# A change to a kernel

A Trainium2 kernel in raw Bass. Each change is traced through the code before it is run; then its result is given, and at the end why.

## The inputs

From the reference program:

~~~python
D_MODEL = 1024
BATCH = 1
SEQ = 256
DEPTH = 2
GRID_W = 64
CTX_LEN = 256
CONV_CH = 256
CONV_WIDTH = 31
NAT_HEADS = 4
NAT_HEAD_DIM = 64
NAT_W = NAT_HEADS * NAT_HEAD_DIM
NAT_KH = 8
NAT_KW = 16
FNET_GROUPS = 4
FNET_GROUP_DIM = 64
FNET_W = FNET_GROUPS * FNET_GROUP_DIM
GQA_Q_HEADS = 8
GQA_KV_HEADS = 2
GQA_HEAD_DIM = 64
GQA_Q_W = GQA_Q_HEADS * GQA_HEAD_DIM
GQA_KV_W = GQA_KV_HEADS * GQA_HEAD_DIM
GQA_WINDOW = 128
GQA_BLOCK = 128
ROPE_BASE = 10000.0
PEER_HEADS = 8
PEER_N_KEYS = 128
PEER_N_EXPERTS = PEER_N_KEYS * PEER_N_KEYS
PEER_TOPK = 16
PEER_D_KEY = 256
PEER_CHUNK = 128
N_BRANCH = 4
LN_EPS = 1e-5
NEG_INF = -1e30
DEEPNORM_ALPHA = (2 * DEPTH) ** 0.25
DEEPNORM_BETA = (8 * DEPTH) ** -0.25
IN_SIZES = (2 * CONV_CH, NAT_W, NAT_W, NAT_W, FNET_W, GQA_Q_W, GQA_KV_W, GQA_KV_W, N_BRANCH * D_MODEL)
IN_TOTAL = sum(IN_SIZES)
kernel_name = "hybrid_parallel_branch_peer_diffusion_block"
_drawn_inputs = setup_inputs
def setup_inputs(seed: int = 0) -> dict:
    key = jax.random.key(seed)
    ks = jax.random.split(key, 28)
    f32 = jnp.float32
    D = D_MODEL
    L = DEPTH
    def nrm(k, shape, s):
        return jax.random.normal(k, shape, f32) * s
    return {
        "x": nrm(ks[0], (BATCH, SEQ, D), 1.0),
        "c": nrm(ks[1], (BATCH, D), 1.0),
        "ctx": nrm(ks[2], (BATCH, CTX_LEN, D), 1.0),
        "c_ctx": nrm(ks[3], (D,), 1.0),
        "w_ada": nrm(ks[4], (L, D, 6 * D), D ** -0.5),
        "b_ada": nrm(ks[5], (L, 6 * D), 0.01),
        "w_in": nrm(ks[6], (L, D, IN_TOTAL), D ** -0.5),
        "b_in": nrm(ks[7], (L, IN_TOTAL), 0.01),
        "conv_w": nrm(ks[8], (L, CONV_WIDTH, CONV_CH), CONV_WIDTH ** -0.5),
        "conv_b": nrm(ks[9], (L, CONV_CH), 0.01),
        "conv_ln_g": 1.0 + nrm(ks[10], (L, CONV_CH), 0.1),
        "conv_ln_b": nrm(ks[11], (L, CONV_CH), 0.01),
        "nat_rpb": nrm(ks[12], (L, NAT_HEADS, 2 * NAT_KH - 1, 2 * NAT_KW - 1), 0.1),
        "gqa_sink": nrm(ks[13], (L, GQA_Q_HEADS), 1.0),
        "w_branch_a": nrm(ks[14], (L, CONV_CH, D), CONV_CH ** -0.5),
        "w_branch_b": nrm(ks[15], (L, NAT_W, D), NAT_W ** -0.5),
        "w_branch_c": nrm(ks[16], (L, FNET_W, D), FNET_W ** -0.5),
        "w_branch_d": nrm(ks[17], (L, GQA_Q_W, D), GQA_Q_W ** -0.5),
        "w_out": nrm(ks[18], (L, D, D), D ** -0.5 * DEEPNORM_BETA),
        "ln1_g": 1.0 + nrm(ks[19], (L, D), 0.1),
        "ln1_b": nrm(ks[20], (L, D), 0.01),
        "peer_wq": nrm(ks[21], (L, D, PEER_HEADS * PEER_D_KEY), D ** -0.5),
        "peer_k1": nrm(ks[22], (L, PEER_HEADS, PEER_N_KEYS, PEER_D_KEY // 2), (PEER_D_KEY // 2) ** -0.5),
        "peer_k2": nrm(ks[23], (L, PEER_HEADS, PEER_N_KEYS, PEER_D_KEY // 2), (PEER_D_KEY // 2) ** -0.5),
        "peer_u": nrm(ks[24], (L, PEER_N_EXPERTS, D), D ** -0.5),
        "peer_v": nrm(ks[25], (L, PEER_N_EXPERTS, D), DEEPNORM_BETA),
        "ln2_g": 1.0 + nrm(ks[26], (L, D), 0.1),
        "ln2_b": nrm(ks[27], (L, D), 0.01),
    }
def setup_inputs(seed=0):
    import zlib
    import numpy as np
    out = dict(_drawn_inputs(seed))
    spreads = {}
    factors = {'b_in': 4.754,
     'conv_b': 16.24,
     'conv_ln_b': 22.208,
     'nat_rpb': 5.342,
     'gqa_sink': 8.0,
     'ln2_b': 2.857}
    for name, (base, spread) in spreads.items():
        noise = np.random.default_rng([zlib.crc32(name.encode()), seed]).standard_normal(out[name].shape)
        drawn = base * np.exp(spread * noise) if base else spread * noise
        out[name] = __import__('jax').numpy.asarray(drawn.astype(out[name].dtype))
    for name, factor in factors.items():
        out[name] = (out[name] * factor).astype(out[name].dtype)
    return out
~~~

## The kernel

This version passes the check below. Parts that the changes do not touch are left out, as marked.

~~~python
import concourse.bass as bass
from concourse import mybir
from contextlib import ExitStack
F32 = mybir.dt.float32
BF16 = mybir.dt.bfloat16
U32 = mybir.dt.uint32
ALU = mybir.AluOpType
ACT = mybir.ActivationFunctionType
AX = mybir.AxisListType.X
D = 1024
P = 128
TOK = 256
TT = TOK // P
KD = D // P
DEPTH = 2
GRID_W = 64
ROWS = TOK // GRID_W
TAPS = 31
DH = 64
NAT_H, GQA_H = 4, 8
RPB_W = 31
NAT_DR = 15
NB = 4
KEPT = 3
HEADS, TOPK, NKEY = 8, 16, 128
SEG = 2 * HEADS
PAIR_B, PAIR_C = TOPK, TOPK + 7 * 8
PAIRS = PAIR_C + 8
LN_EPS = 1e-5
ALPHA = (2 * DEPTH) ** 0.25
SCALE = DH ** -0.5
LOWEST = -3.0e38
# ... lines 33 to 45 stand in the diff
SLOT = GATE_B
WAVE = TT * 2 * TOK + 2 * P + P + 2 * TOK
ADA = 8
ROW_TILES = [(0, i) for i in range(ADA, 24)] + [(1, i) for i in range(24)]
# ... lines 50 to 57 stand in the diff
    def __init__(self, layer, stream, f, front, early, apart):
        self.l, self.s, self.f, self.front, self.early, self.apart = layer, stream, f, front, early, apart
UNITS_CV = [("T", 0, 0, ("cv", 0)), ("T", 0, 1, ("cv", 1)), ("T", 1, 0, ("cv", 2)), ("T", 1, 1, ("cv", 3))]
UNITS_Q = [("T", 2, 0, ("nq", 0)), ("T", 2, 1, ("nq", 1))]
UNITS_K = [("T", 3, 0, ("nk", 0)), ("T", 3, 1, ("nk", 1))]
UNITS_V = [("N", 4, 0, 0), ("N", 4, 0, 1)]
UNITS_F = [("N", 5, 1, 0), ("N", 5, 1, 1)]
UNITS_GQ = [("Q", 6, 0, ("gq", 0)), ("Q", 6, 1, ("gq", 1)), ("Q", 7, 0, ("gq", 2)), ("Q", 7, 1, ("gq", 3))]
UNITS_GKV = [("T", 8, 0, ("gk", 0)), ("V", 8, 1, 0), ("V", 8, 1, 1)]
ALL_UNITS = UNITS_CV + UNITS_Q + UNITS_K + UNITS_V + UNITS_F + UNITS_GQ + UNITS_GKV
KV_UNITS = UNITS_K + UNITS_V + UNITS_GKV
REST_UNITS = UNITS_CV + UNITS_Q + UNITS_F + UNITS_GQ
KV0 = Front(0, 1, KV_UNITS, False)
FL0 = Front(0, 0, ALL_UNITS, True)
# ... lines 72 to 78 stand in the diff
OF = {LAT0: BL0, CTX0: BC0, LAT1: BL1}
BESIDE = {FC0: BL0, FL1: BC0}
VECTOR_TAPS = (FL0, FC0, FL1,)
ORDER = [LAT0, CTX0, LAT1]
SLACK = 2 * GRP
SCRIPT = [("ada", 0, 0, 4), ("norm", KV0), ("ada", 0, 4, 8), ("norm", FL0), ("front", KV0), ("front", FL0),
          ("back", BL0),
          ("norm", FC0), ("front", FC0), ("back", BC0),
          ("after", 0, 0, SLACK), ("residual", LAT0, 0), ("after", 0, 1, SLACK), ("residual", LAT0, 1),
          ("norm", FL1), ("front", FL1), ("early", BL1),
          ("after", 1, 0, SLACK), ("residual", CTX0, 0), ("norm", KV1A), ("front", KV1A), ("part", BL1),
          ("after", 1, 1, 0), ("residual", CTX0, 1),
          ("norm", KV1B), ("front", KV1B), ("back", BL1),
          ("after", 2, 0, SLACK), ("residual", LAT1, 0), ("after", 2, 1, 0), ("residual", LAT1, 1)]
SHARE = {"ada": 1.0, "ln": 1.5, "unit": 0.9, "fft": 0.9, "rope": 1.2, "job": 2.0, "conv": 1.3, "gate": 1.1, "out": 0.9,
         "sum": 1.5, "rows": 2.5, "wq": 0.95, "sel": 2.5, "res": 2.0,
         "late": 2.4, "cut": 0.8, "part": 1.2}
TILE_READY = "tile ready"
LATE = 8
BEHIND = 4
X_BANKS = {("front", "unit"): (0, 1, 4, 5), ("front", "sel"): (0, 1, 4, 5),
           ("back", "out"): (0, 1, 4, 5)}
class Weave:
    def __init__(self):
        self.seen, self.ready, self.done, self.limit = [], 0, 0, TT * P
        self.stage, self.stages = None, []
    def token(self, experts):
        self.stages.append(self.stage)
        next(experts)
        self.done += 1
    def run(self, parts, experts, tile_ready=None):
        credit = 0.0
        for what, *args in SCRIPT:
            if what == "after":
                turn, tile, slack = args
                while self.done < turn * TOK + (tile + 1) * P + slack:
                    assert self.done < min(self.ready, self.limit)
                    self.token(experts)
                continue
            for step in parts[what](*args):
                self.seen.append(step)
                self.stage = (what, step)
                if step == TILE_READY:
                    self.ready += P
                    if tile_ready:
                        tile_ready()
                    continue
                room = min(self.ready, self.limit)
                credit = credit + SHARE[step] if self.done < room else 0.0
                while credit >= 1.0 and self.done < room:
                    self.token(experts)
                    credit -= 1.0
            if what == "residual":
                self.limit += P
            self.stage = None
class Chain:
    def __init__(self, eng, sem):
        self.eng, self.sem, self.n = eng, sem, 0
    def add(self, ins):
        self.n += 1
        ins.then_inc(self.sem, 1)
# ... lines 140 to 170 left out
def front_counts(r):
    act = sum(u[0] in "TQ" for u in r.units)
    n = dict(xnT=r.nt, u_ready=r.nt, unit=len(r.units), unit_act=act, unit_dve=len(r.units) - act)
    if r.own:
        n["unit"] += 6
# ... lines 176 to 180 left out
def build(nc, x, ctx, ccols, cols_c, w_ada, w_rows, w_in, w_gate, w_out, w_q, w_key, b_in, nat_bias, gqa_sink, peer_uv0, peer_uv1,
          ident_c, wave_c, band_c, iota_c, strip_c, out):
    es = ExitStack()
    with es:
# ... lines 185 to 188 left out
        def part(of, at, shape, dt=F32):
# ... lines 190 to 197 left out
            elif len(shape) == 3:
                v = v.rearrange("p (a b c) -> p a b c", a=shape[0], b=shape[1])
            return v
        ring = sb("ring", [P, SLOTS, 2 * D])
        silu_c = part(ring[:, 1, :], 0, [KD, 32])
# ... lines 203 to 205 left out
        W = sb("W", [P, NW, SLOT])
# ... lines 207 to 301 left out
        junk = ring[:, SLOTS - 2, :].rearrange("p (h d) -> p h d", h=2)
        crow = ring[:, SLOTS - 1, :].rearrange("p (s d) -> p s d", s=2)
# ... lines 304 to 323 left out
        w_land = [sem(f"weights_landed{k}") for k in range(NW)]
# ... lines 325 to 340 left out
        class At:
            def __init__(self, base):
                self.base = base
            def __getitem__(self, n):
                return stage[n]
            def at(self, n, v):
                return v + self.base.get(n, 0)
        at_of = {}
        reached = {}
        for what, *args in SCRIPT:
# ... lines 351 to 357 left out
            if what == "front":
                adds = front_counts(key)
            elif what == "back":
# ... lines 361 to 365 left out
        expert_land = [sem(f"expert_rows_landed{k}") for k in range(SLOTS)]
        dotted = sem("half_rows_dotted")
        summed = sem("halves_summed")
        weighed = sem("groups_weighed")
        xr_land = [sem("x_rows_landed0"), sem("x_rows_landed1")]
        xb_s = sem("x_broadcast")
        gelu_s = sem("gelu_done")
        w_s = sem("expert_weights_ready")
        y_out = sem("sums_copied")
        out_s = sem("out_written")
        kept_s = [sem("even_gates_kept"), sem("odd_gates_kept")]
        block = es.enter_context(nc.Block())
        woven = {}
        def token(g, k):
            return g // NR * P + k * NR + g % NR
        def slot_of(q, n):
            whole = q * TOK + n
            return whole % SLOTS, 16 * (whole // SLOTS + 1)
        def mod_count(l, part_):
            return (1, 2)[part_] if l == 0 else 3
        def row_banks(f, tt):
            return (4, 4, 4) if f == LAT1 and tt == 0 else (2, 4, 2)
        def y_of(f, tt):
            return ysb[:, :] if tt == 0 else scratch[:, 1, :] if f == CTX0 else y_second
        def s_of(s, n, e):
            return bank((6 if s == 0 and n % 2 else 2) + e)
        def exp_of(s, n):
            if s:
                return part(scr, n % 3 * 2 * TOK, [2, TOK])
            return part(scr, n % 3 * D, [2, 2 * TOK]) if n % 3 < 2 else part(ysb, 0, [2, 2 * TOK])
        def late_exps(g):
            return part(mix, 14 * TOK, [8, P]) if g == 2 else part(scr, g * D, [8, P])
        def first_part(n):
            br, c, qt = JOBS[n]
            return yb[:, (2, 6)[br] + c, qt * P:(qt + 1) * P]
        def group_out(g):
            at = (2, 6, 8)[g]
            return yb[:, at:at + 2, :].rearrange("p c t -> p (c t)")
        def x_plan(stages):
            banks, used = [], {}
            for n in range(len(ORDER) * TOK):
                own = X_BANKS.get(stages[n], (0, 1)) if n < 2 * TOK else (2, 3) if n >= 2 * TOK + P and n % 2 else (0, 1)
                for h in range(2):
                    b = min(own, key=lambda k: used.get(k, -1)) if len(own) > 2 else own[h]
                    used[b] = len(banks)
                    banks.append(b)
            return banks
        def x_ahead(stages, n):
            return len(X_BANKS.get(stages[n], (0, 1))) - 2 if n + 1 < 2 * TOK and stages[n] == stages[n + 1] else 0
        def gate_order(b):
            return BY_SWEEP if b is BC0 else BY_TILE
        def gate_turn(b, n):
            return n + (b is BC0 and n >= AMID)
        def gate_bank(b, n, c0, c1):
            return bank(2 + gate_turn(b, n) % 4, c0, c1)
        conv_bank = 2 + AMID % 4
        def unit_bank(n, c1=TOK):
            return bank(2 + n % 2, 0, c1)
        def out_bank(m):
            return bank(m % (4 if m < KD else 2), 0, P)
        def query_pass(b):
            return 16 * (apart_turn(b) + 1)
# ... lines 428 to 434 stand in the diff
        def _(sp):
            read_by, rows_asked = [], [0]
            def wtile(reader, value, *srcs):
                n = len(read_by)
                if n >= NW:
                    sp.wait_ge(*read_by[n - NW])
                read_by.append((reader, value))
                at = 0
                for src in srcs:
                    width = src.shape[-1]
                    sp.dma_start(W[:, n % NW, at:at + width], src).then_inc(w_land[n % NW], 16)
                    at += width
                return n % NW
            def rtile():
                n = rows_asked[0]
                if n == len(ROW_TILES):
                    return
                rows_asked[0] += 1
                if n >= ROW_SLOTS:
                    sp.wait_ge(row_done, n - ROW_SLOTS + 1)
                sp.dma_start(ring[:, ROW_AT + n % ROW_SLOTS, :], w_rows[n]).then_inc(row_land[n % ROW_SLOTS], 16)
            def layer_rows(l):
                sp.dma_start(brow[:, 0:4 * P], b_in[l, C_NV * P:C_GQ * P].partition_broadcast(P)).then_inc(lrow_s, 16)
                sp.dma_start(brow[:, 4 * P:5 * P],
                             b_in[l, C_GV * P:C_GATE * P].partition_broadcast(P)).then_inc(lrow_s, 16)
                sp.dma_start(sink[:, :], gqa_sink[l].partition_broadcast(P)).then_inc(lrow_s, 16)
            def ada(l, lo, hi):
                for i in range(lo, hi):
                    wtile(ada_p, i + 1, w_ada[i])
                    if l == 0 and i == 2:
                        sp.dma_start(X[:, 1], ctx[0].rearrange("(t p) d -> p t d", p=P)).then_inc(x_land[1], 16)
                    if l == 0 and i == 7:
                        layer_rows(0)
                        sp.dma_start(X[:, 0], x[0].rearrange("(t p) d -> p t d", p=P)).then_inc(x_land[0], 16)
                        for dst, src in [(band[:, :, :], band_c), (iota[:, :], iota_c)]:
                            sp.dma_start(dst, src).then_inc(consts, 16)
                        sp.dma_start(bias[:, :, :, :], nat_bias[0]).then_inc(bias_s, 16)
            def norm(r):
                pass
            def front(r):
                a = at_of["front", r]
# ... lines 476 to 487 stand in the diff
                    wave_slot[r] = len(read_by) % NW
                    if r.s == 0:
                        wtile(a["roped"], a.at("roped", 1), wave_c)
                    else:
                        wtile(a["unit"], a.at("unit", len(r.units) + 6), wave_c)
            def query_weights(b):
                if b is BL0:
                    sp.wait_ge(row_done, len(ROW_TILES))
                else:
                    sp.wait_ge(weighed, ORDER.index(b.f) * NG)
                for t in range(QUERY_SLOTS):
                    sp.dma_start(ring[:, query_slot(b, t), :], w_q[b.l, t]).then_inc(query_land[t], 16)
            def back(b):
                a, l = at_of["back", b], b.l
                if b.early:
                    for k in range(2):
                        sp.wait_ge(kept_s[k], 8 * KD)
                    query_weights(b)
                if b.early:
                    for j in range(KD):
                        merge_slot[j] = wtile(a["merged"], a.at("merged", 2 * j + 2), kept_gates[j],
                                              w_gate[l, j, :, TILE + 2 * P:GATE_A],
                                              w_gate[l, j, :, GATE_A + TILE + 2 * P:GATE_A + GATE_B])
                if not b.early:
                    for n, (j, g) in enumerate(gate_order(b)):
                        if n % 2 == 0:
                            tile_of = w_gate[l, j, :, GATE_A:GATE_A + GATE_B] if g else w_gate[l, j, :, 0:GATE_A]
                            wtile(a["gate"], a.at("gate", n + 2), tile_of)
                            if b is BL0:
                                for _ in range(1 if not g else 3 if j == 0 else 2):
                                    rtile()
                for t in range(4 * TT if b.apart else 4):
                    wtile(a["wo"], a.at("wo", 2 * t + 2), w_out[l, t % 4])
                    if b is BL0:
                        rtile()
                assert rows_asked[0] == len(ROW_TILES)
                if b.apart:
                    wtile(a["sc_ps"], a.at("sc_ps", 16), w_key[l])
                    if not b.early:
                        query_weights(b)
                    return
                for t in range(8):
                    wtile(a["wo"], a.at("wo", KD + 2 * t + 2), w_q[l, t])
                    if t == 2:
                        sp.wait_ge(a["xnT"], a.at("xnT", TT))
                        sp.dma_start(scr, w_key[l]).then_inc(a["kT_land"], 16)
            def early(b):
                a, before = at_of["early", b], at_of["back", BC0]
                sp.wait_ge(before["sel_s"], before.at("sel_s", 2 * TT))
                sp.dma_start(bias[:, :, :, :], nat_bias[1]).then_inc(bias_s, 16)
                for j in range(KD):
                    wtile(a["gate"], a.at("gate", 4 * j + 2), w_gate[b.l, j, :, 0:TILE + 2 * P])
                    wtile(a["gate"], a.at("gate", 4 * j + 4), w_gate[b.l, j, :, GATE_A:GATE_A + TILE + 2 * P])
            def part_(b):
                pass
            def residual(f, tt):
                if f == LAT1:
                    a = at_of["residual", f]
                    sp.wait_ge(a["x_new"], a.at("x_new", tt + 1))
                    sp.dma_start(out[0, tt * P:(tt + 1) * P], X[:, 0, tt, :]).then_inc(out_s, 16)
            for dst, src in [(cc[:, :, :], ccols), (ident[:, :], ident_c), (cols[:, :, :], cols_c), (strips[:, :], strip_c)]:
                sp.dma_start(dst, src).then_inc(first, 16)
            parts = dict(ada=ada, norm=norm, front=front, early=early, part=part_, back=back, residual=residual)
# ... lines 551 to 555 left out
        def _(pool):
# ... lines 557 to 568 left out
            def norm(r):
                for tt in r.tiles:
                    yield "ln"
            def front(r):
                for tt in r.tiles:
                    yield "ln"
                for n in range(len(r.units)):
                    for half in range(2):
                        yield "unit"
# ... lines 578 to 580 left out
                if r.own:
# ... lines 582 to 640 left out
            def ask(n):
# ... lines 642 to 650 left out
                if whole >= SLOTS:
                    pool.wait_ge(weighed, (whole - SLOTS) // GRP + 1)
                t = token(n // GRP, n % GRP)
                slot, _ = slot_of(q, n)
                if b.apart and SLOTS - QUERY_SLOTS <= n < SLOTS:
                    pool.wait_ge(a["wo"], a.at("wo", TT * KD + 16 + 2 * (n - SLOTS + QUERY_SLOTS) + 2))
                pool.indirect_dma_start(ring[:, slot, :], None, (peer_uv0, peer_uv1)[b.l],
                                        bass.IndirectOffsetOnAxis(eT[:, f % 2, t:t + 1], 0)).then_inc(expert_land[slot], 16)
            def ask_ahead():
                while asked[0] < min(weave.done + 1 + LEAD, weave.ready):
                    ask(asked[0])
                    asked[0] += 1
            def experts():
                while True:
                    ask_ahead()
                    yield
            weave.run(dict(ada=ada, norm=norm, front=front, early=early, part=part_, back=back, residual=residual), experts(), ask_ahead)
        @block.tensor
        def _(pe):
            T = nc.tensor
            tiles, landed = [0], [0] * NW
            def arrived(transfers=1):
                n = tiles[0]
                tiles[0] += 1
                landed[n % NW] += 16 * transfers
                pe.wait_ge(w_land[n % NW], landed[n % NW])
                return n % NW
            def ada_product(l, i, pb):
                s_ = arrived()
                if i >= 2:
                    pe.wait_ge(ada_c, i - 1)
                for k in range(KD):
                    last = T.matmul(PS[32 * (k % 4):32 * (k % 4) + 32, pb * 512:pb * 512 + 2 * P], silu_c[:, k, :],
                                    W[:, s_, k * 2 * P:(k + 1) * 2 * P], start=(k < 4), stop=(k >= 4))
                last.then_inc(ada_p, 1)
            def ada_turn(l, i, cb):
                pe.wait_ge(ada_c, i + 1)
                for c in range(2):
                    last = T.matmul(bank(cb, 4 * i + 2 * c, 4 * i + 2 * c + 2), stage_c[:, i % 2, c * P:(c + 1) * P],
                                    strips[:, :], start=True, stop=True)
                last.then_inc(ada_t, 1)
            def ada(l, lo, hi):
                for i in range(lo, hi):
                    ada_product(l, i, 2 + i % 2)
                    if i > lo:
                        ada_turn(l, i - 1, 4)
                    if i == hi - 1:
                        ada_turn(l, i, 4)
                    yield "ada"
            def norm(r):
                for tt in r.tiles:
                    yield "ln"
            def transposes(a, normed, tiles=tuple(range(TT)), at=(2, 4)):
                for n, tt in enumerate(tiles):
                    pe.wait_ge(normed["xn"], normed.at("xn", n + 1))
                    for k in range(KD):
                        last = T.transpose(bank(at[tt] + k // 4, (k % 4) * P, (k % 4 + 1) * P),
                                           scratch[:, tt, k * P:(k + 1) * P], ident[:, :])
                    last.then_inc(a["xnT"], 1)
                    yield "ln"
            def row(at, col):
                for k in range(KD):
                    last = T.matmul(bank(at + k // 4, (k % 4) * P, (k % 4 + 1) * P),
                                    col[:, k:k + 1].to_broadcast([P, P]), ident[:, :], start=True, stop=True)
                return last
# ... lines 716 to 722 stand in the diff
                if r is KV0:
                    pe.wait_ge(mod_s, 1)
                if r is KV1B:
                    norm_rows_made(1, (2, 6))
                if r is FL0:
                    for tt in r.tiles:
                        yield "ln"
                else:
                    yield from transposes(a, at_of["norm", r], r.tiles)
                pe.wait_ge(a["u_ready"], a.at("u_ready", r.nt))
                kinds = [u[0] in "TQ" for u in r.units]
                slot = None
                def evacuated(m):
                    if kinds[m]:
                        pe.wait_ge(a["unit_act"], a.at("unit_act", sum(kinds[:m + 1])))
# ... lines 738 to 747 stand in the diff
                        wk = W[:, slot, k * 2 * P:(k + 1) * 2 * P]
                        go = dict(start=(k == 0), stop=(k == KD - 1))
                        if kind in "TQ":
                            last = T.matmul(unit_bank(n, r.nt * P), wk[:, blk * P:(blk + 1) * P], u_[:, k, r.cols], **go)
                        elif kind == "N":
                            last = T.matmul(unit_bank(n), u_[:, k, dst * P:(dst + 1) * P], wk, **go)
                        else:
                            last = T.matmul(unit_bank(n, P), u_[:, k, dst * P:(dst + 1) * P], wk[:, P:2 * P], **go)
                        if k == KD // 2 - 1:
                            yield "unit"
                    last.then_inc(a["unit"], 1)
                    if r is KV0 and n == 0:
                        for _ in transposes(at_of["front", FL0], at_of["norm", FL0], FL0.tiles, (6, 0)):
                            pass
                    yield "unit"
                na, nu = sum(kinds), len(r.units)
                pe.wait_ge(a["unit_dve"], a.at("unit_dve", nu - na))
                pe.wait_ge(a["unit_act"], a.at("unit_act", na))
                if r in BESIDE:
                    b = at_of["back", BESIDE[r]]
                    pe.wait_ge(b["sel"], b.at("sel", TT))
                    T.transpose(bank(3, 0, P), isel_s[:, 0, :], ident[:, :])
                    T.transpose(bank(3, P, 2 * P), ts[:, :, :].rearrange("p h k -> p (h k)"), ident[:, :])\
                        .then_inc(b["selT"], 1)
                    pe.wait_ge(b["sel_s"], b.at("sel_s", 2 * TT))
                    yield "sel"
                    yield TILE_READY
                if not r.own:
                    return
                assert arrived() == wave_slot[r]
                x_back(4, 5)
                dft, dftg, rot, _ = waves(r)
                for q in range(4):
                    cs, ct = q // 2, q % 2
                    for tt in range(TT):
                        last = T.matmul(bank(2 + q, 0, TOK), nvf[r.s][:, tt, 2 * P + ct * P:2 * P + (ct + 1) * P],
                                        dft[:, tt, cs, :], start=(tt == 0), stop=(tt == TT - 1))
                    last.then_inc(a["unit"], 1)
                    if q % 2:
                        yield "fft"
                pe.wait_ge(a["unit_act"], a.at("unit_act", na + 4))
                for ct in range(2):
                    for cs in range(2):
                        last = T.matmul(bank(2 + ct, 0, TOK), dftg[:, cs, :], fs[:, cs, ct, :],
                                        start=(cs == 0), stop=(cs == 1))
                    last.then_inc(a["unit"], 1)
                yield "fft"
                pe.wait_ge(a["unit_act"], a.at("unit_act", na + 6))
                if r.s == 0:
                    for q in range(5):
                        last = T.matmul(PS[:, 2 * 512 + q * TOK:2 * 512 + (q + 1) * TOK], rot, gqk[:, q, :],
                                        start=True, stop=True)
                    last.then_inc(a["ropemm"], 1)
                    if r is FL0:
                        conv_mean(at_of["back", BL0], 1)
                    yield "rope"
                    if r is FL0:
                        conv_variance(at_of["back", BL0], 1)
                    pe.wait_ge(a["roped"], a.at("roped", 1))
                    yield "rope"
# ... lines 808 to 822 left out
            def gate_half(b, slot, n, k0=0, k1=KD):
                wg = W[:, slot, 0:TILE].rearrange("p (k b n) -> p k b n", k=KD, b=2)
                for k in range(k0, k1):
                    T.matmul(gate_bank(b, n, 0, TOK), wg[:, k, n % 2, :], uT[:, k, :], start=(k == 0), stop=(k == KD - 1))
            def gates(b, a, slot):
                for n, (j, g) in enumerate(gate_order(b)):
                    if n and n % 2 == 0:
                        slot = arrived()
# ... lines 831 to 837 left out
                    elif gate_turn(b, n) >= 4:
                        before = gate_turn(b, n) - 4
                        pe.wait_ge(a["merged"], a.at("merged", before + (before < AMID or b is not BC0)))
                    if n >= 2:
                        gate_half(b, slot, n, 0, KD // 2)
                    yield "gate"
                    if n >= 2:
                        gate_half(b, slot, n, KD // 2, KD)
# ... lines 846 to 850 left out
                    for k in range(YB_TILES[g]):
                        last = T.matmul(gate_bank(b, n, TOK, 2 * TOK), W[:, slot, w0 + k * P:w0 + (k + 1) * P],
# ... lines 853 to 855 left out
            def early(b):
# ... lines 857 to 859 left out
                for n in range(4 * KD):
                    g = n % 4
                    if g % 2 == 0:
                        slot = arrived()
# ... lines 864 to 867 left out
                    wg = W[:, slot, 0:TILE].rearrange("p (k b n) -> p k b n", k=KD, b=2)
# ... lines 869 to 873 left out
                    if g % 2 == 0:
                        for k in range(2):
                            last = T.matmul(bank(2 + n % 4, TOK, 2 * TOK), W[:, slot, TILE + k * P:TILE + (k + 1) * P],
# ... lines 877 to 881 left out
            def merge(a):
                for j in range(KD):
                    slot = arrived(3)
                    for m, (at, kt) in enumerate(((2, 2), (6, 4))):
# ... lines 886 to 888 left out
                        for k in range(kt):
                            w0 = KEPT * TOK + (2 * m + k) * P
                            last = T.matmul(bank(2 + n % 4, TOK, 2 * TOK), W[:, slot, w0:w0 + P], yb[:, at + k, :],
# ... lines 892 to 898 left out
            def apart(b, a):
                l = b.l
                base = TT * KD
                slot = None
                for m in range(base):
                    tt, n = m // KD, m % KD
                    if n % 2 == 0:
                        slot = arrived()
                    if m >= 4 and m != KD:
                        pe.wait_ge(a["wo_s"], a.at("wo_s", m - (3 if m < KD else 1)))
                    for k in range(KD):
                        last = T.matmul(out_bank(m), W[:, slot, k * 2 * P + n % 2 * P:k * 2 * P + (n % 2 + 1) * P],
# ... lines 911 to 922 left out
                keys = part(W[:, arrived(), :], 0, [SEG, NKEY])
                def unit(tt, u):
# ... lines 925 to 929 left out
                    for k in range(KD):
                        w0 = k * 2 * P + u % 2 * P
                        last = T.matmul(bank(2 + u % 2, 0, P), ring[:, query_slot(b, u // 2), w0:w0 + P], uT[:, k, tt * P:(tt + 1) * P],
# ... lines 933 to 954 left out
                for u in range(16):
                    unit(0, u)
# ... lines 957 to 966 left out
                for u in range(16 - BEHIND):
                    unit(1, u)
# ... lines 969 to 980 left out
                for q in range(LATE):
                    u = 16 - BEHIND + q
                    if u < 16:
                        unit(1, u)
# ... lines 985 to 1006 left out
            def back(b):
# ... lines 1008 to 1057 left out
                for n in range(0 if b.early else len(JOBS) + 3):
# ... lines 1059 to 1063 left out
                    if not b.early and 0 <= ahead < 2:
                        if not ahead:
                            begun.append(arrived())
# ... lines 1067 to 1083 left out
                slot = None
                for n in range(KD):
                    if n % 2 == 0:
                        slot = arrived()
                    if n >= 2:
                        pe.wait_ge(a["wo_s"], a.at("wo_s", n - 1))
                    for k in range(KD):
                        last = T.matmul(unit_bank(n), W[:, slot, k * 2 * P + n % 2 * P:k * 2 * P + (n % 2 + 1) * P],
# ... lines 1092 to 1118 left out
                for u in range(21):
                    if u < 16:
                        if u % 2 == 0:
                            slot = arrived()
# ... lines 1123 to 1126 left out
                        for k in range(KD):
                            last = T.matmul(bank(2 + u % 2, 0, TOK),
                                            W[:, slot, k * 2 * P + u % 2 * P:k * 2 * P + (u % 2 + 1) * P], uT[:, k, :],
# ... lines 1130 to 1161 left out
            def part_(b):
                a = at_of["part", b]
                x_back(4, 5)
                for n, (br, c, qt) in enumerate(JOBS):
# ... lines 1166 to 1168 left out
                    for e, r_ in enumerate(halves()):
                        q_ = of_q[r_, c, qt * P:(qt + 1) * P]
                        own, ctx_ = (nkb_l[r_, c, :], nkb_c[r_, c, 0:P]) if br == 0 else (gqk[r_, 4, :], gkc[r_, 0:P])
                        T.matmul(bank(2 + e, 0, TOK), q_, own, start=True, stop=True)
# ... lines 1173 to 1269 left out
            def experts():
                for q, f in enumerate(ORDER):
                    b = OF[f]
                    a = at_of["back", b]
                    def weigh(g):
# ... lines 1275 to 1278 left out
                        for h in range(2):
                            for k in range(GRP):
                                slot, _ = slot_of(q, g * GRP + k)
                                last = T.matmul(PS[k * NR:(k + 1) * NR, (6 + h) * 512:(7 + h) * 512],
                                                zcol[:, g % 2, k, NR - 1 - at:2 * NR - 1 - at],
                                                ring[:, slot, D + h * 512:D + (h + 1) * 512],
# ... lines 1285 to 1310 left out
            woven["pe"].run(dict(ada=ada, norm=norm, front=front, early=early, part=part_, back=back, residual=residual), experts())
        @block.scalar
        def _(act):
# ... lines 1314 to 1334 left out
            def norm(r):
                for tt in r.tiles:
# ... lines 1337 to 1339 left out
            def spread(a, n, tiles, t0=0):
                act.wait_ge(a["stat"], a.at("stat", n + 1))
                A(sd[:, t0:t0 + tiles], mv[:, t0:t0 + tiles, 1:2].rearrange("p t a -> p (t a)"), ACT.Sqrt, bias=eps[:, 0:1])\
                    .then_inc(a["std"], 1)
            def modulate(a, l, s, u_, shift, scale, tiles=tuple(range(TT))):
# ... lines 1345 to 1347 left out
                for n, tt in enumerate(tiles):
# ... lines 1349 to 1356 left out
            def front(r):
                a, l, s = at_of["front", r], r.l, r.s
                if r is KV1B:
                    act.wait_ge(weighed, 2 * NG)
                    norm_rows_kept(1, (2, 6))
                if r is FL0:
                    for tt in r.tiles:
                        yield "ln"
                else:
                    yield from modulate(a, l, s, uK if r is KV0 else uT, 0, 8, r.tiles)
# ... lines 1367 to 1371 left out
                for n, (kind, tile, blk, dst) in enumerate(r.units):
                    yield "unit"
                    if kind in "TQ":
                        col = R_GQ + dst[1] if kind == "Q" else 2 * tile + blk
                        act.wait_ge(a["unit"], a.at("unit", n + 1))
# ... lines 1377 to 1384 left out
                    if r is KV0 and 1 <= n < 5:
                        f_ = at_of["front", FL0]
# ... lines 1387 to 1392 left out
                    yield "unit"
# ... lines 1394 to 1397 left out
                if not r.own:
                    return
                nu = len(r.units)
                for q in range(4):
                    act.wait_ge(a["unit"], a.at("unit", nu + q + 1))
# ... lines 1403 to 1405 left out
                for q in range(2):
                    act.wait_ge(a["unit"], a.at("unit", nu + 4 + q + 1))
# ... lines 1408 to 1469 left out
            def apart(b, a):
# ... lines 1471 to 1478 left out
                def unit(tt, u):
# ... lines 1480 to 1510 left out
                for u in range(16):
# ... lines 1512 to 1515 left out
                    unit(0, u)
# ... lines 1517 to 1524 left out
                for u in range(16 - BEHIND):
                    unit(1, u)
# ... lines 1527 to 1544 left out
                for q in range(LATE):
                    u = 16 - BEHIND + q
                    if u < 16:
                        unit(1, u)
# ... lines 1549 to 1575 left out
            def back(b):
# ... lines 1577 to 1601 left out
                f_ = at_of["front", b.front]
# ... lines 1603 to 1656 left out
            def part_(b):
                a, f_ = at_of["part", b], at_of["front", b.front]
# ... lines 1659 to 1726 left out
            def experts():
                for q, f in enumerate(ORDER):
                    behind = {LAT0: CTX0}.get(f)
                    for n in range(TOK):
                        g, k = n // GRP, n % GRP
                        if k == GRP - 1:
# ... lines 1733 to 1736 left out
                            elif behind is not None:
# ... lines 1738 to 1750 left out
            woven["act"].run(dict(ada=ada, norm=norm, front=front, early=early, part=part_, back=back, residual=residual), experts())
        @block.vector
        def _(dve):
# ... lines 1754 to 1766 left out
            def spread(a, n, tiles, t0=0):
                dve.wait_ge(a["std"], a.at("std", n + 1))
                ch.link(V.reciprocal(sd[:, t0:t0 + tiles], sd[:, t0:t0 + tiles]))
            def normalised(dst, src, t):
                return V.tensor_scalar(dst, src, mv[:, t, 0:1], sd[:, t:t + 1], ALU.subtract, ALU.mult)
            def normed_rows(a, s, turn, tiles=tuple(range(TT))):
                stats([X[:, s, tt, :] for tt in tiles], a["stat"], tiles[0])
                spread(a, turn, len(tiles), tiles[0])
                for tt in tiles:
                    before = a.at("xnT", tt + 1 if a is at_of["norm", FL0] else tt + 1 - TT if len(tiles) == TT else 0)
# ... lines 1777 to 1789 left out
            def row_products():
                dve.wait_ge(crow_s, 2)
                for n, (l, i) in enumerate(ROW_TILES):
                    slot = n % ROW_SLOTS
                    dve.wait_ge(row_land[slot], 16 * (n // ROW_SLOTS + 1))
                    if n:
                        dve.wait_ge(row_done, n)
                    for c in range(2):
                        for s_ in range(2):
                            w_ = ring[:, ROW_AT + slot, c * D:(c + 1) * D]
# ... lines 1800 to 1813 left out
            def convolve(r):
                a = at_of["front", r]
                b = [b for b in OF.values() if b.front is r][0]
# ... lines 1817 to 1840 left out
            def norm(r):
                if r in (KV0, FL0):
                    dve.wait_ge(x_land[r.s], 16)
                if r is KV1A:
                    for k in range(2):
                        dve.wait_ge(kept_s[k], 8 * KD)
                yield from normed_rows(at_of["norm", r], r.s, 0, r.tiles)
            def front(r):
                a, l, s = at_of["front", r], r.l, r.s
                for tt in r.tiles:
# ... lines 1851 to 1859 left out
                def taken(n):
                    kind, tile, blk, dst = r.units[n]
                    if kind == "N":
                        dve.wait_ge(a["unit"], a.at("unit", n + 1))
                        V.tensor_tensor(nvf[s][:, dst, blk * 2 * P:(blk + 1) * 2 * P], unit_bank(n),
                                        brow[:, blk * 2 * P:(blk + 1) * 2 * P], ALU.add).then_inc(a["unit_dve"], 1)
                    elif kind == "V":
                        dve.wait_ge(a["unit"], a.at("unit", n + 1))
# ... lines 1868 to 1871 left out
                for n in range(len(r.units)):
# ... lines 1873 to 1880 left out
                    yield "unit"
# ... lines 1882 to 1885 left out
                    yield "unit"
                taken(len(r.units) - 1)
# ... lines 1888 to 1893 left out
                if not r.own:
# ... lines 1895 to 1947 left out
            def gates(b, a, beside):
# ... lines 1949 to 1963 left out
                for n in range(NB * KD):
                    if n:
                        merged(n - 1)
                    if b is BC0 and n == AMID + 1:
                        for _ in taps[b.front]:
# ... lines 1969 to 1981 left out
            def early(b):
                a = at_of["early", b]
                for _ in taps.get(b.front, ()):
# ... lines 1985 to 2020 left out
            def back(b):
# ... lines 2022 to 2079 left out
                else:
                    yield from gates(b, a, rows if b is BL0 else taps[b.front])
# ... lines 2082 to 2133 left out
            def second_selection(b, r):
                a, f = at_of["back", b], at_of["front", r]
# ... lines 2136 to 2332 left out
            def residual(f, tt):
# ... lines 2334 to 2346 left out
                own = at_of["residual", f, tt]
                dve.wait_ge(a["stat"], own.at("stat", 1))
                dve.wait_ge(a["rows2"], a.at("rows2", 3 * tt + 2))
                V.scalar_tensor_tensor(y_of(f, tt), y_of(f, tt), mv[:, 0, 0:1], two(r1), ALU.subtract, ALU.mult).then_inc(a["y_scaled"], 1)
                spread(own, 0, 1)
# ... lines 2352 to 2357 left out
            def experts():
                for q, f in enumerate(ORDER):
                    for n in range(TOK):
                        g, k = n // GRP, n % GRP
                        slot, landed = slot_of(q, n)
                        dve.wait_ge(expert_land[slot], landed)
                        for h in range(2):
                            u_half = ring[:, slot, h * 512:(h + 1) * 512]
# ... lines 2366 to 2388 left out
            woven["dve"].run(dict(ada=ada, norm=norm, front=front, early=early, part=part_, back=back, residual=residual), experts())
# ... lines 2390 to 2429 left out
def laid_out(inputs):
# ... lines 2431 to 2433 left out
    def tiles(w, width):
# ... lines 2435 to 2437 left out
    per = {n: [] for n in ("cols_c", "w_in", "w_gate", "w_out", "w_q", "w_key", "nat_bias")}
# ... lines 2439 to 2444 left out
    for l in range(DEPTH):
        w = inputs["w_in"][l]
        gq = w[:, C_GQ * P:C_GK * P].reshape(D, 2, 4, DH).transpose(0, 2, 1, 3).reshape(D, 4 * P)
        bq = inputs["b_in"][l][C_GQ * P:C_GK * P].reshape(2, 4, DH).transpose(1, 0, 2).reshape(-1)
        own = np.concatenate([w[:, 0:C_GQ * P], gq, w[:, C_GK * P:C_GATE * P]], axis=1)
        per["w_in"].append(tiles(own, 2 * P))
# ... lines 2451 to 2459 left out
        per["w_out"].append(tiles(inputs["w_out"][l], 2 * P))
        per["w_q"].append(tiles(inputs["peer_wq"][l], 2 * P))
# ... lines 2462 to 2471 left out
    out["w_ada"] = np.ascontiguousarray(tiles(inputs["w_ada"][0][:, 0:ADA * 2 * P], 2 * P))
# ... lines 2473 to 2494 left out
~~~

## The check

Each version is built for the chip and then run in the instruction-level simulator with its race detector on. The run must end, and the outputs must be finite and agree with the reference within bounds. A version can fail by a data race, a semaphore race, a deadlock, NaN or inf, wrong values, a read of memory that it has not written, or a refusal by the build. The simulator fills memory that was never written with NaN and refuses most reads of bytes that still belong to an earlier tile.

## Change 1, to the kernel above

~~~diff
--- before.py
+++ after.py
@@ -33,13 +33,13 @@
 C_NV, C_GQ, C_GK, C_GV, C_GATE = 8, 12, 16, 17, 18
 R_ADA, R_CB, R_CG, R_CLB, R_GQ, R_CW, R_L1, R_L2, R_END = 50, 98, 100, 102, 104, 108, 170, 186, 202
 GRP = 4
-SLOTS = 10
+SLOTS = 11
 QUERY_SLOTS = 8
 ZW = 63
 NG = TOK // GRP
 NR = NG // TT
-NW = 3
-LEAD = 8
+NW = 2
+LEAD = 9
 TILE = 2 * D
 GATE_A = TILE + 4 * P
 GATE_B = TILE + 6 * P
@@ -50,8 +50,8 @@
 ROW_SLOTS, ROW_AT = 6, 2
 LAT0, CTX0, LAT1 = 0, 1, 2
 class Front:
-    def __init__(self, layer, stream, units, own, tiles=tuple(range(TT)), weights=None):
-        self.l, self.s, self.units, self.own, self.tiles, self.weights = layer, stream, units, own, tiles, weights
+    def __init__(self, layer, stream, units, own, tiles=tuple(range(TT))):
+        self.l, self.s, self.units, self.own, self.tiles = layer, stream, units, own, tiles
         self.t0, self.nt = tiles[0], len(tiles)
         self.cols = slice(self.t0 * P, (self.t0 + self.nt) * P)
 class Back:
@@ -72,7 +72,7 @@
 FC0 = Front(0, 1, REST_UNITS, True)
 FL1 = Front(1, 0, ALL_UNITS, True)
 KV1A = Front(1, 1, UNITS_K + UNITS_V[0:1] + UNITS_GKV[0:2], False, (0,))
-KV1B = Front(1, 1, UNITS_K + UNITS_V[1:2] + [UNITS_GKV[0], UNITS_GKV[2]], False, (1,), KV1A)
+KV1B = Front(1, 1, UNITS_K + UNITS_V[1:2] + [UNITS_GKV[0], UNITS_GKV[2]], False, (1,))
 BL0 = Back(0, 0, LAT0, FL0, False, True)
 BC0 = Back(0, 1, CTX0, FC0, False, False)
 BL1 = Back(1, 0, LAT1, FL1, True, True)
@@ -428,7 +428,7 @@
         def apart_turn(b):
             return [c for c in OF.values() if c.apart].index(b)
         def norm_rows(l):
-            return ring[:, (0, 2)[l], :].rearrange("p (r d) -> p r d", r=2)
+            return ring[:, (0, 2 * TOK % SLOTS)[l], :].rearrange("p (r d) -> p r d", r=2)
         def query_slot(b, t):
             return (ORDER.index(b.f) * TOK + SLOTS - QUERY_SLOTS + t) % SLOTS
         @block.sync
@@ -476,12 +476,9 @@
                 if r is FL1:
                     sp.wait_ge(a["unit_dve"], a.at("unit_dve", 0))
                     layer_rows(1)
-                if r.weights:
-                    return
-                last = a if r is not KV1A else at_of["front", KV1B]
                 for n, u in enumerate(r.units):
                     if n + 1 == len(r.units) or r.units[n + 1][1] != u[1]:
-                        wtile(a["unit"], last.at("unit", n + 1), w_in[r.l, u[1]])
+                        wtile(a["unit"], a.at("unit", n + 1), w_in[r.l, u[1]])
                         if r in (KV0, FL0):
                             rtile()
                 if r.own:
@@ -716,7 +713,6 @@
             def norm_rows_made(l, at):
                 for q in range(2):
                     row(at[q], cols[:, l, R_L1 + q * KD:R_L1 + (q + 1) * KD]).then_inc(lnrow_p, 1)
-            front_slots = {}
             def front(r):
                 a = at_of["front", r]
                 u_ = uK if r is KV0 else uT
@@ -738,10 +734,8 @@
                     else:
                         pe.wait_ge(a["unit_dve"], a.at("unit_dve", m + 1 - sum(kinds[:m + 1])))
                 for n, (kind, tile, blk, dst) in enumerate(r.units):
-                    if r.weights:
-                        slot = front_slots[tile]
-                    elif not n or r.units[n - 1][1] != tile:
-                        slot = front_slots[tile] = arrived()
+                    if not n or r.units[n - 1][1] != tile:
+                        slot = arrived()
                     if n >= 2:
                         evacuated(n - 2)
                     for k in range(KD):
~~~

### Trace

1. Hunks in order.
 - Constants: `SLOTS` 10→11, `NW` 3→2, `LEAD` 8→9. These touch `ring`, `W`, `expert_land`, `w_land`, `junk`, `crow`, `slot_of` and `query_slot`.
 - `Front` loses its `weights` argument, and `KV1B` no longer names `KV1A`.
 - `norm_rows(1)` moves from ring slot 2 to `2 * TOK % SLOTS`.
 - The sync `front` loads tiles for KV1B too, and KV1A's tiles carry KV1A's own `unit` counts.
 - The tensor engine drops `front_slots` and calls `arrived()` for every new tile.

2. Space. `ring` gains 2·1024·4 = 8192 B per partition. `W` loses one SLOT of 2048+768 = 2816 floats, or 11264 B. The net is 3072 B less. `expert_land` gains one semaphore and `w_land` loses one, so that count is unchanged.

3. Startup residents of the ring. `norm_rows(0)` is slot 0, `silu_c` is slot 1, row tiles are 2..7, `junk` is 9 and `crow` is 10. These are pairwise disjoint. BL0's query slots are (0+3+t)%11 = 3..10. They overlap row tiles, `junk` and `crow`, but `query_weights` first waits `row_done` for all 40 rows, and the row products are the readers of `crow`.

4. Does expert slot 2, no longer a query slot, overwrite a row tile too early? Asks n = 0..2 use slots 0, 1 and 2. Asking is capped by `weave.ready`, which grows only at `TILE_READY`. The selection behind that point needs query products, which need `query_land`, which follows `row_done` 40. The wait on the selection itself would be in left-out lines 642–650. Given that wait, the printed dependency puts slot 2's readers first.

5. LAT1's slots. Whole index 512 gives slot 512%11 = 6, which is also `norm_rows(1)`. Query slots are (512+3+t)%11 = 9, 10, 0, 1, 2, 3, 4, 5. Slots 6, 7 and 8 are free of query weights, so the norm rows in 6 are not hit. The writer of slot 6 waits `weighed` 2·NG in KV1B, and the query load waits `weighed, ORDER.index(b.f) * NG` = 128. All 512 earlier tokens are finished by then.

6. Reuse by gathers. Ask whole = 11 waits `weighed` (11−11)//4+1 = 1, and its former tenant is token 0. Ask 512 waits (501)//4+1 = 126, tenant 501 in group 125. The last, 767, waits 756//4+1 = 190, tenant 756 in group 189. All are covered.

7. Can `LEAD` 9 block the pool queue? At `done` = d the furthest ask is d+9, waiting for group (d−2)//4. With the old values it was d+8−10 = d−2, the same group. For the apart wait, n = 9 gives t = 6, and formerly n = 8 gave t = 6. The `wo` threshold is therefore the same at every d, so no new cycle arises.

8. KV1A and KV1B tiles. KV1A's units lie in tiles 3, 3, 4, 8, 8, so sync loads after n = 1, 2, 4 with thresholds 2, 3, 5. The tensor engine calls `arrived()` at n = 0, 2, 3, so three against three. KV1B has the same pattern. Its first tile waits for KV1A's tile 4 (`unit` 3) and its second for tile 8 (`unit` 5), both met inside KV1A. `part_` sits between, and its printed matmuls read `nkb_l`, `gqk` and their peers, not `W`. Sync reaches `query_weights` only after these loads, and none of them needs that wait.

9. Slots held across arrivals. The wave tile of FL0 is guarded by `roped`, which the tensor engine awaits before leaving the front. `merge` calls `arrived(3)`, matching three `dma_start` calls in one `wtile`. With 16·3 on one slot, `landed` accumulates correctly for n % 2. Each printed matmul group uses only its newest slot, so depth 2 is enough for data safety. `wave_slot` and `merge_slot` follow `NW`.

10. Does shallower prefetch close a cycle with the row tiles? They are issued behind weight tiles on the same sync queue. KV0 asks 3, FL0 9, BL0's gates 4+7·3 = 25, total 37. The last three follow wo tiles 0, 1 and 2. Wo tile 2 now waits read_by[n−2], which is wo tile 0 (`wo` 2). Formerly it waited for the last gate pair. Wo tile 0 is read only by `apart`, after the branch sum is complete. If the vector engine takes row 39 before its final `merged(31)`, this locks. The place of the final rows is in left-out lines 1969–1981 and beyond, so neither result follows from the printed code.

11. The same question inside the gates. Pair m now waits for pair m−2, whose gates need merged count about 2m−6. Formerly it was 2m−8. Rows asked by then exceed 12+1.5m, ahead of one row per gate for a moderate start. The FL0 interleave is in left-out lines 1873–1885. A tight distribution could stall, but no printed line makes it stall.

12. BC0's query tiles. At t = 2 `wtile` now waits for w_q tile 0 (`wo` KD+2) before sync sends `w_key` to `scr`. The tensor loop issues units 0 and 1 from tiles 0 and 1, which are already loadable. The loop runs to 21, so scores lag the queries. A key wait placed before unit 1 would lock, and that line is left out. Tile 3 waits for tile 1, which is met in order.

13. Early ada tiles. Tile i = 2 waits `ada_p` 1, produced from tile 0 alone. The X and ctx loads behind it are not needed by product 0, so this start does not lock.

14. Weighing. Slot arithmetic, counts and space all close. The riskiest new access is the reloaded KV1B tile in a two-deep `W`, closed by `wtile(a["unit"], a.at("unit", n + 1), ...)` with one `arrived()` per tile. The remaining danger is a cycle at the last row tiles or at the key load, both depending on unprinted placements. The forecast is a pass, with a hang as the main alternative.

Verdict before the run: it passes the check (chance of passing: 66 in 100).

### Result

The version passed the check. It also gave the right result on a Trainium2 chip.

## Why change 1 passed

A near version deadlocked:

~~~text
DeadlockException: Deadlock detected!
simulate(): machine quiescent with 10 timeline(s) still parked — deadlock:
  Core 0: PE waits for SP, SP waits for PE.
  Core 0: PE is stuck at I-9660 (EventSemaphore, just before kernel.py:751): weights_landed1 (Sem107) is 864 and must be >= 880. SP I-372 (DMACopy, kernel.py:445) would add 16, but SP is stuck at it; 16 more instructions would add to it.
  Core 0: SP is stuck at I-372 (DMACopy, kernel.py:445): unit (Sem139) is 78 and must be >= 82. PE I-9673 (Matmult, kernel.py:751) would add 1, but comes 11 instructions after I-9660, where PE is stuck; 6 more instructions would add to it.
[cut]
~~~

From that version to this one (the hunks that bear on the fault; 2 others are left out):

~~~diff
--- before.py
+++ after.py
@@ -73,5 +73,5 @@
 FL1 = Front(1, 0, ALL_UNITS, True)
 KV1A = Front(1, 1, UNITS_K + UNITS_V[0:1] + UNITS_GKV[0:2], False, (0,))
-KV1B = Front(1, 1, UNITS_K + UNITS_V[1:2] + [UNITS_GKV[0], UNITS_GKV[2]], False, (1,), KV1A)
+KV1B = Front(1, 1, UNITS_K + UNITS_V[1:2] + [UNITS_GKV[0], UNITS_GKV[2]], False, (1,))
 BL0 = Back(0, 0, LAT0, FL0, False, True)
 BC0 = Back(0, 1, CTX0, FC0, False, False)
@@ -477,10 +477,7 @@
                     sp.wait_ge(a["unit_dve"], a.at("unit_dve", 0))
                     layer_rows(1)
-                if r.weights:
-                    return
-                last = a if r is not KV1A else at_of["front", KV1B]
                 for n, u in enumerate(r.units):
                     if n + 1 == len(r.units) or r.units[n + 1][1] != u[1]:
-                        wtile(a["unit"], last.at("unit", n + 1), w_in[r.l, u[1]])
+                        wtile(a["unit"], a.at("unit", n + 1), w_in[r.l, u[1]])
                         if r in (KV0, FL0):
                             rtile()
@@ -739,8 +735,6 @@
                         pe.wait_ge(a["unit_dve"], a.at("unit_dve", m + 1 - sum(kinds[:m + 1])))
                 for n, (kind, tile, blk, dst) in enumerate(r.units):
-                    if r.weights:
-                        slot = front_slots[tile]
-                    elif not n or r.units[n - 1][1] != tile:
-                        slot = front_slots[tile] = arrived()
+                    if not n or r.units[n - 1][1] != tile:
+                        slot = arrived()
                     if n >= 2:
                         evacuated(n - 2)
~~~

The riskiest place is KV1A and KV1B under `NW = 2`. The deciding rule comes from the code: `wtile` sends tile n only after the release value of tile n−2. KV1A reads three tiles (3, 4, 8), so its third load waits for the first to be released. Here that value is `a.at("unit", n + 1)`, KV1A's own second unit, which needs nothing from the third tile. KV1B loads its tiles again, with one `arrived()` each.

The near version kept KV1A's tiles for KV1B through `last.at("unit", n + 1)`. Earlier fronts give 7 + 25 + 18 + 25 = 75 units, and KV1A gives 5, so KV1B's second unit is 82. The message shows exactly this: `unit` is 78, which is 75 plus the three units from tiles 3 and 4, and SP must see 82. PE needs the third tile (`weights_landed1` 864, not 880). The seven missing increments, one named plus six more, are KV1A's last two units and KV1B's five. Three held tiles cannot fit two slots. The kernel before the change held them safely because `NW = 3`: its third tile waited on a tile from before KV1A.

The trace in hindsight. The forecast was right. Step 8 decided it: thresholds 2, 3 and 5 are all met inside KV1A, and three arrivals meet three loads in each front. Step 14 names the same line. One detail of step 12 is false: units 0 and 1 both read w_q tile 0, since the tensor loop calls `arrived()` only when `u % 2 == 0`, and tile 1 serves units 2 and 3. Its conclusion stands, because tile 0 is released at `wo` KD+2, which is unit 1. The slot, token, unit and row counts recount correctly. Steps 10, 11 and 12 left possible cycles open at the last row tiles, inside the gates and at the `w_key` load, because the deciding lines are left out; the pass settles that none of them locks this version. Step 11's "moderate start" was a guess. Step 4 leaned on left-out lines for the selection wait.

To carry over. When a ring of weight buffers gets shallower, list each release value that lies in a later phase, and count how many tiles must be held at once before that phase can begin. That count must not exceed the new depth.
